# A change to a kernel

A Trainium2 kernel in Tile. Each change is traced through the code before it is run; then its result is given, and at the end why.

## The inputs

From the reference program:

~~~python
D_MODEL = 2048
BATCH = 1
SEQ = 256
DEPTH = 2
DEC_BATCH = 8
DEC_SEQ = 1
PAST_LEN = 2048
PAGE_SIZE = 128
N_MIXERS = 2
N_CONV_LAYERS = (DEPTH + 1) // N_MIXERS
N_HGRN_LAYERS = DEPTH // N_MIXERS
D_CONV = D_MODEL
CONV_WIDTH = 31
HGRN_EXPAND = 128
HGRN_HEADS = D_MODEL // HGRN_EXPAND
HGRN_DK = HGRN_EXPAND
HGRN_DV = D_MODEL // HGRN_HEADS
CHUNK = 64
D_FF = 5632
FFN_WIDTH = 3
EPS = 1e-6
kernel_name = "hybrid_conformer_hgrn2_convffn_step"
_drawn_inputs = setup_inputs
def setup_inputs(seed: int = 0) -> dict:
    key = jax.random.key(seed)
    ks = jax.random.split(key, 32)
    def nrm(k, shape, scale):
        return jax.random.normal(k, shape, dtype=jnp.float32) * scale
    D = D_MODEL
    return {
        'x_prompt': nrm(ks[0], (BATCH, SEQ, D), 1.0),
        'x_sample': nrm(ks[1], (DEC_BATCH, DEC_SEQ, D), 1.0),
        'state_conv': nrm(ks[2], (N_CONV_LAYERS, DEC_BATCH, CONV_WIDTH - 1, D_CONV), 0.5),
        'state_hgrn': nrm(ks[3], (N_HGRN_LAYERS, DEC_BATCH, HGRN_HEADS, HGRN_DK, HGRN_DV), 0.3),
        'state_ffn': nrm(ks[4], (DEPTH, DEC_BATCH, FFN_WIDTH - 1, 2 * D_FF), 1.0),
        'norm_mix': 1.0 + nrm(ks[5], (DEPTH, D), 0.02),
        'norm_ffn': 1.0 + nrm(ks[6], (DEPTH, D), 0.02),
        'norm_final': 1.0 + nrm(ks[7], (D,), 0.02),
        'conv_w_pw1': nrm(ks[8], (N_CONV_LAYERS, D, 2 * D_CONV), D ** -0.5),
        'conv_b_pw1': nrm(ks[9], (N_CONV_LAYERS, 2 * D_CONV), 0.02),
        'conv_w_dw': nrm(ks[10], (N_CONV_LAYERS, CONV_WIDTH, D_CONV), CONV_WIDTH ** -0.5),
        'conv_b_dw': nrm(ks[11], (N_CONV_LAYERS, D_CONV), 0.02),
        'conv_ln_g': 1.0 + nrm(ks[12], (N_CONV_LAYERS, D_CONV), 0.02),
        'conv_ln_b': nrm(ks[13], (N_CONV_LAYERS, D_CONV), 0.02),
        'conv_w_pw2': nrm(ks[14], (N_CONV_LAYERS, D_CONV, D), D_CONV ** -0.5),
        'conv_b_pw2': nrm(ks[15], (N_CONV_LAYERS, D), 0.02),
        'hgrn_w_q': nrm(ks[16], (N_HGRN_LAYERS, D, HGRN_HEADS * HGRN_DK), D ** -0.5),
        'hgrn_w_f': nrm(ks[17], (N_HGRN_LAYERS, D, HGRN_HEADS * HGRN_DK), D ** -0.5),
        'hgrn_w_i': nrm(ks[18], (N_HGRN_LAYERS, D, HGRN_HEADS * HGRN_DV), D ** -0.5),
        'hgrn_w_g': nrm(ks[19], (N_HGRN_LAYERS, D, D), D ** -0.5),
        'hgrn_w_o': nrm(ks[20], (N_HGRN_LAYERS, D, D), D ** -0.5),
        'hgrn_lb_raw': nrm(ks[21], (N_HGRN_LAYERS, HGRN_HEADS * HGRN_DK), 1.0),
        'hgrn_norm_g': 1.0 + nrm(ks[22], (N_HGRN_LAYERS, D), 0.02),
        'ffn_w_up': nrm(ks[23], (DEPTH, D, 2 * D_FF), D ** -0.5),
        'ffn_w_dw': nrm(ks[24], (DEPTH, FFN_WIDTH, 2 * D_FF), FFN_WIDTH ** -0.5),
        'ffn_b_dw': nrm(ks[25], (DEPTH, 2 * D_FF), 0.02),
        'ffn_w_down': nrm(ks[26], (DEPTH, D_FF, D), D_FF ** -0.5),
    }
def setup_inputs(seed=0):
    import zlib
    import numpy as np
    out = dict(_drawn_inputs(seed))
    spreads = {}
    factors = {'norm_final': 7.904,
     'conv_ln_g': 3.535,
     'conv_ln_b': 3.67,
     'hgrn_norm_g': 22.235,
     'ffn_b_dw': 2.981,
     'norm_ffn': 2.761,
     'conv_b_pw2': 4.614}
    for name, (base, spread) in spreads.items():
        noise = np.random.default_rng([zlib.crc32(name.encode()), seed]).standard_normal(out[name].shape)
        drawn = base * np.exp(spread * noise) if base else spread * noise
        out[name] = __import__('jax').numpy.asarray(drawn.astype(out[name].dtype))
    for name, factor in factors.items():
        out[name] = (out[name] * factor).astype(out[name].dtype)
    return out
~~~

## The kernel

This version passes the check below.

~~~python
from contextlib import ExitStack
from itertools import zip_longest
import concourse.bass as bass
import concourse.tile as tile
from concourse import mybir
from concourse._compat import with_exitstack
F32 = mybir.dt.float32
F32R = mybir.dt.float32r
I32 = mybir.dt.int32
AF = mybir.ActivationFunctionType
ALU = mybir.AluOpType
AX = mybir.AxisListType
PSUM = bass.MemoryType.PSUM
DRAM = bass.MemoryType.DRAM
P = 128
D = 2048
KT = D // P
SEQ = 256
NB = 8
T = SEQ + NB
CW = 31
HEADS = 16
DFF = 5632
FT = DFF // P
CHUNKS = 4
FC = FT // CHUNKS
EPS = 1e-6
LV = [0, 1, 2, 4, 8, 16, 32]
_FIELDS = [
    ("norm_mix", 2 * KT), ("lb_raw", KT), ("b_pw1", 2 * KT), ("b_dw", KT), ("ln_g", KT), ("ln_b", KT), ("b_pw2", KT),
    ("norm_ffn", 2 * KT), ("norm_final", KT), ("hgrn_g", KT), ("w_dw", KT * CW),
    ("ffn_w", 2 * 2 * FT * 3), ("ffn_b", 2 * 2 * FT),
]
COL, NPAR = {}, 0
for _n, _w in _FIELDS:
    COL[_n] = NPAR
    NPAR += _w
NATIVE = {("pw1", n) for n in range(2 * KT)} | {("pw2", 0), ("pw2", 1)}
AHEAD = 2
LOADS = 4
GATE_AFTER = (3, 4, 6, 7, 9, 10, 12, 13, 15)
HGRN, _g = [], 0
for _h in range(HEADS):
    HGRN += [("hf", _h), ("hq", _h), ("hi", _h)]
    if _h in GATE_AFTER:
        HGRN.append(("hg", _g))
        _g += 1
HGRN += [("hg", _h) for _h in range(_g, HEADS)]
@with_exitstack
def kernel_body(ctx: ExitStack, tc: tile.TileContext, a: dict):
    nc = tc.nc
    vec, act, pe = nc.vector, nc.scalar, nc.tensor
    ctx.enter_context(tc.manual_schedule(engines={mybir.EngineType.PE, mybir.EngineType.Activation, mybir.EngineType.DVE}))
    cp = ctx.enter_context(tc.tile_pool(name="cp", bufs=1))
    sp = ctx.enter_context(tc.tile_pool(name="sp", bufs=1))
    wp = ctx.enter_context(tc.tile_pool(name="wp", bufs=3))
    ps = ctx.enter_context(tc.tile_pool(name="ps", bufs=5, space=PSUM))
    def bank(name):
        return ps.tile([P, 512], F32, tag="pt", name=name)
    xall = cp.tile([P, KT, T], F32, tag="x", name="x")
    x = [xall[:, k, :] for k in range(KT)]
    par = cp.tile([P, NPAR], F32, tag="par", name="par")
    cst = cp.tile([P, P + len(LV) * 64], F32, tag="cst", name="cst")
    ones = cp.tile([P, P], F32, tag="ones", name="ones")
    vec.memset(ones, 1.0)
    near = COL["w_dw"]
    nc.sync.dma_start(par[:, :near], a["par"][:, :near])
    ident = cst[:, :P]
    def pcol(name, i):
        c = COL[name] + i
        return par[:, c : c + 1]
    order = []
    for i in range(KT):
        order += [("pw1", i), ("pw1", KT + i)]
    order += [("pw2", i) for i in range(KT)]
    def ffn_order(layer):
        ups = [[(f"up{layer}", j) for f in range(c * FC, c * FC + FC) for j in (f, FT + f)] for c in range(CHUNKS)]
        dns = [[(f"dn{layer}", c * KT + n) for n in range(KT)] for c in range(CHUNKS)]
        seq = ups[0]
        for c in range(1, CHUNKS):
            seq = seq + ups[c] + dns[c - 1]
        return seq + dns[-1]
    order += ffn_order(0)
    order += HGRN
    order += [("ho", i) for i in range(KT)]
    order += ffn_order(1)
    raw, parts = {}, {}
    cnt = dict(load=0, hi=0, lo=0, use=0)
    def depth(key):
        return FC if key[0].startswith("dn") else KT
    def load(between=None):
        if cnt["load"] < len(order):
            key = order[cnt["load"]]
            w = wp.tile([P, KT, P], F32, tag="w", name=f"w_{key[0]}_{key[1]}")
            src = a[key[0]][key[1]].rearrange("p (k m) -> p k m", m=P)
            if between is None:
                nc.sync.dma_start(w[:, : depth(key), :], src)
            else:
                for k in range(0, KT, 4):
                    between(k)
                    nc.sync.dma_start(w[:, k : k + 4, :], src[:, k : k + 4, :])
            raw[key] = w
            cnt["load"] += 1
    def split_hi():
        if cnt["hi"] < len(order):
            key = order[cnt["hi"]]
            cnt["hi"] += 1
            if key in NATIVE:
                parts[key] = (raw.pop(key), None)
                return
            kk = depth(key)
            wh = wp.tile([P, KT, P], F32R, tag="wh", name=f"wh_{key[0]}_{key[1]}")
            act.copy(wh[:, :kk, :], raw[key][:, :kk, :])
            parts[key] = (wh, None)
    def split_lo():
        if cnt["lo"] < len(order):
            key = order[cnt["lo"]]
            cnt["lo"] += 1
            if key in NATIVE:
                return
            kk = depth(key)
            wl = wp.tile([P, KT, P], F32R, tag="wl", name=f"wl_{key[0]}_{key[1]}")
            wh = parts[key][0]
            vec.tensor_tensor(out=wl[:, :kk, :], in0=raw.pop(key)[:, :kk, :], in1=wh.bitcast(F32)[:, :kk, :], op=ALU.subtract)
            parts[key] = (wh, wl)
    def upto(what, fn, i):
        while cnt[what] < min(i, len(order)):
            fn()
    todo = [([], [], []) for _ in range(12)]
    def later(slots, fn, last=False, first=False):
        todo[slots][0 if first else 2 if last else 1].append(fn)
    def turn():
        todo.append(([], [], []))
        return todo.pop(0)
    def flush():
        for _ in range(len(todo)):
            for fns in turn():
                for fn in fns:
                    fn()
    def step(pt, ww, k, last, rhs, full):
        wh, wl = ww
        if wl is None:
            pe.matmul(pt[:, :T], wh[:, k, :], full[k], start=(k == 0), stop=last)
            return
        rh, rl = rhs[k]
        pe.matmul(pt[:, :T], wh[:, k, :], rh, start=(k == 0), stop=False)
        pe.matmul(pt[:, :T], wh[:, k, :], rl, start=False, stop=False)
        pe.matmul(pt[:, :T], wl[:, k, :], rh, start=False, stop=last)
    def slot(keys, rhs, full=None, ahead=AHEAD):
        upto("hi", split_hi, cnt["use"] + len(keys))
        upto("lo", split_lo, cnt["use"] + len(keys))
        pts = []
        for key in keys:
            assert order[cnt["use"]] == key, (order[cnt["use"]], key)
            cnt["use"] += 1
            pts.append((bank(f"p_{key[0]}_{key[1]}"), parts.pop(key)))
        upto("load", load, cnt["use"] - 1 + LOADS)
        for k in range(depth(keys[0])):
            for pt, ww in pts:
                step(pt, ww, k, k == depth(keys[0]) - 1, rhs, full)
        begin, early, late = turn()
        for fn in begin:
            fn()
        upto("hi", split_hi, cnt["use"] + ahead)
        for fn in early:
            fn()
        upto("lo", split_lo, cnt["use"] + ahead)
        for fn in late:
            fn()
        return [pt for pt, _ in pts]
    def rsqrt_steps(y, v, t):
        yi = y.bitcast(I32)
        yield vec.tensor_scalar(out=yi, in0=v.bitcast(I32), scalar1=1, scalar2=None, op0=ALU.arith_shift_right)
        yield vec.tensor_scalar(out=yi, in0=yi, scalar1=-1.0, scalar2=float(0x5F3759DF), op0=ALU.mult, op1=ALU.add)
        for _ in range(3):
            yield vec.tensor_tensor(out=t, in0=v, in1=y, op=ALU.mult)
            yield vec.scalar_tensor_tensor(out=t, in0=t, scalar=-0.5, in1=y, op0=ALU.mult, op1=ALU.mult)
            yield vec.scalar_tensor_tensor(out=y, in0=t, scalar=1.5, in1=y, op0=ALU.add, op1=ALU.mult)
    def rsqrt(y, v, t):
        for _ in rsqrt_steps(y, v, t):
            pass
    class Stats:
        def __init__(self, name):
            self.name, self.n = name, 0
            self.y = sp.tile([P, T], F32, tag="rstd", name=f"rstd_{name}", bufs=2)
        def square(self, src):
            sq = sp.tile([P, T], F32, tag="sq", name=f"sq_{self.name}_{self.n}", bufs=3)
            act.activation(sq, src, AF.Square)
            return sq
        def add(self, sq):
            if self.n == 0:
                self.acc = sp.tile([P, T], F32, tag="acc", name=f"acc_{self.name}")
                self.first = sq
            else:
                vec.tensor_tensor(out=self.acc, in0=self.first if self.n == 1 else self.acc, in1=sq, op=ALU.add)
            self.n += 1
        def finish(self, pt=None):
            if pt is None:
                pt = ps.tile([P, 512], F32, tag="st", name=f"st_{self.name}", bufs=1)
                pe.matmul(pt[:, :T], ones, self.acc, start=True, stop=True)
            v = sp.tile([P, T], F32, tag="nv", name=f"nv_{self.name}")
            t = sp.tile([P, T], F32, tag="nt", name=f"nt_{self.name}")
            vec.tensor_scalar(out=v, in0=pt[:, :T], scalar1=1.0 / D, scalar2=EPS, op0=ALU.mult, op1=ALU.add)
            rsqrt(self.y, v, t)
    def high(k, src, name, scale=None, h=None):
        if h is None:
            h = sp.tile([P, T], F32R, tag=f"h{k}", name=f"h_{name}_{k}")
        if scale is None:
            act.copy(h, src)
        else:
            act.activation(h, src, AF.Identity, scale=scale)
        return h
    def low(k, src, h, name, scale=None, lo=None):
        if lo is None:
            lo = sp.tile([P, T], F32R, tag=f"l{k}", name=f"l_{name}_{k}")
        if scale is None:
            vec.tensor_tensor(out=lo, in0=src, in1=h.bitcast(F32), op=ALU.subtract)
        else:
            vec.scalar_tensor_tensor(out=lo, in0=src, scalar=scale, in1=h.bitcast(F32), op0=ALU.mult, op1=ALU.subtract)
        return h, lo
    def residual(n, pt, st, hl, name, scale, bias=None):
        hold = {}
        def add():
            if bias is None:
                vec.tensor_tensor(out=x[n], in0=x[n], in1=pt[:, :T], op=ALU.add)
            else:
                vec.scalar_tensor_tensor(out=x[n], in0=pt[:, :T], scalar=bias, in1=x[n], op0=ALU.add, op1=ALU.add)
            if st is not None:
                hold["sq"] = st.square(x[n])
            if hl is not None:
                hl.append(high(n, x[n], name, scale(n)))
        def rest():
            if hl is not None:
                hl[n] = low(n, x[n], hl[n], name, scale(n))
            if st is not None:
                st.add(hold["sq"])
        later(0, add)
        later(0, rest, last=True)
    lb = cp.tile([P, KT], F32, tag="lb", name="lb")
    lbc = cp.tile([P, KT], F32, tag="lbc", name="lbc")
    def lower_bounds():
        r = par[:, COL["lb_raw"] : COL["lb_raw"] + KT].unsqueeze(2)
        e = cp.tile([P, KT, 1], F32, tag="e", name="e")
        vec.tensor_reduce(out=lb, in_=r, axis=AX.X, op=ALU.max)
        vec.tensor_tensor(out=e, in0=r, in1=lb.unsqueeze(2), op=ALU.subtract)
        act.activation(e, e, AF.Exp)
        vec.tensor_reduce(out=lb, in_=e, axis=AX.X, op=ALU.add)
        vec.reciprocal(lb, lb)
        vec.tensor_tensor(out=e, in0=e, in1=lb.unsqueeze(2), op=ALU.mult)
        vec.tensor_tensor(out=lb, in0=e[:, :, 0], in1=e[:, :, 0], op=ALU.subtract)
        vec.tensor_scalar(out=lbc, in0=lb, scalar1=-1.0, scalar2=1.0, op0=ALU.mult, op1=ALU.add)
    with ExitStack() as ph:
        gp = ph.enter_context(tc.tile_pool(name="gp", bufs=1))
        cstate = gp.tile([P, KT, CW - 1, NB], F32, tag="cstate", name="cstate")
        lower_bounds()
        load(lambda k: nc.sync.dma_start(xall[:, k : k + 4, :], a["x"][:, k : k + 4, :]))
        upto("load", load, 2)
        nc.sync.dma_start(par[:, near:], a["par"][:, near:])
        upto("load", load, 3)
        nc.sync.dma_start(cstate, a["cs"])
        st = Stats("mix0")
        xr = []
        for k in range(KT):
            sq = st.square(x[k])
            t = sp.tile([P, T], F32, tag=f"h{k}", name=f"xr{k}")
            vec.tensor_scalar(out=t, in0=x[k], scalar1=pcol("norm_mix", k), scalar2=None, op0=ALU.mult)
            st.add(sq)
            xr.append(t)
        csum = gp.tile([P, KT, NB], F32, tag="csum", name="csum")
        ulast = gp.tile([P, KT, CW - 1 + NB], F32, tag="ulast", name="ulast")
        wall = par[:, COL["w_dw"] : COL["w_dw"] + KT * CW].rearrange("p (k j) -> p k j", j=CW)
        def conv_state():
            vec.tensor_tensor(out=cstate, in0=cstate, in1=wall[:, :, : CW - 1].unsqueeze(3).to_broadcast((P, KT, CW - 1, NB)),
                              op=ALU.mult)
            vec.tensor_reduce(out=csum, in_=cstate.rearrange("p k j b -> p k b j"), axis=AX.X, op=ALU.add)
        NM = 4
        c, m = [], {}
        def square(i):
            sq = m["sq", i] = sp.tile([P, T], F32, tag="sq", name=f"sq_ln_{i}", bufs=3)
            act.activation(sq, c[i], AF.Square)
        def summed(i):
            sq = m.pop(("sq", i))
            if i == 0:
                m["d"] = gp.tile([P, T], F32, tag="dsum", name="dsum")
                m["q"] = gp.tile([P, T], F32, tag="qsum", name="qsum")
                vec.tensor_copy(m["d"], c[i])
                vec.tensor_copy(m["q"], sq)
            else:
                vec.tensor_tensor(out=m["d"], in0=m["d"], in1=c[i], op=ALU.add)
                vec.tensor_tensor(out=m["q"], in0=m["q"], in1=sq, op=ALU.add)
        def sigmoid(i, pg):
            sg = m["sg", i] = gp.tile([P, T], F32, tag="sg", name=f"sg{i}", bufs=2)
            if i == 0:
                vec.tensor_tensor(out=sg, in0=pg[:, :T], in1=st.y, op=ALU.mult)
                pg = sg
            act.activation(sg, pg[:, :T], AF.Sigmoid, bias=pcol("b_pw1", KT + i))
        def glu(i, pa):
            sg = m.pop(("sg", i))
            u = gp.tile([P, T], F32, tag="u", name=f"u{i}", bufs=3)
            if i == 0:
                vec.tensor_tensor(out=u, in0=pa[:, :T], in1=st.y, op=ALU.mult)
                pa = u
            vec.scalar_tensor_tensor(out=u, in0=pa[:, :T], scalar=pcol("b_pw1", i), in1=sg, op0=ALU.add, op1=ALU.mult)
            m[i] = u
            ci = gp.tile([P, T], F32, tag=f"c{i}", name=f"c{i}")
            c.append(ci)
            act.activation(ci, u, AF.Identity, scale=pcol("w_dw", i * CW + CW - 1), bias=pcol("b_dw", i))
            act.copy(ulast[:, i, :], u[:, SEQ - CW + 1 :])
        def taps(i, lo, hi):
            u, ci = m[i], c[i]
            if hi == CW - 1:
                part = m["part", i] = gp.tile([P, T], F32, tag="part", name=f"part{i}", bufs=2)
                w = pcol("w_dw", i * CW + CW - 2)
                if i <= NM:
                    vec.memset(part[:, :1], 0.0)
                    vec.tensor_scalar(out=part[:, 1:SEQ], in0=u[:, : SEQ - 1], scalar1=w, scalar2=None, op0=ALU.mult)
                    vec.tensor_copy(part[:, SEQ:], csum[:, i, :])
                else:
                    m0 = m["m0"]
                    vec.scalar_tensor_tensor(out=part[:, 1:SEQ], in0=u[:, : SEQ - 1], scalar=w, in1=m0[:, 1:SEQ],
                                             op0=ALU.mult, op1=ALU.subtract)
                    vec.tensor_scalar(out=part[:, :1], in0=m0[:, :1], scalar1=-1.0, scalar2=None, op0=ALU.mult)
                    vec.tensor_tensor(out=part[:, SEQ:], in0=csum[:, i, :], in1=m0[:, SEQ:], op=ALU.subtract)
                hi -= 1
            for j in range(hi - 1, lo - 1, -1):
                d = CW - 1 - j
                dst = ci if d % 2 == 0 else m["part", i]
                vec.scalar_tensor_tensor(out=dst[:, d:SEQ], in0=u[:, : SEQ - d], scalar=pcol("w_dw", i * CW + j),
                                         in1=dst[:, d:SEQ], op0=ALU.mult, op1=ALU.add)
            if lo == 0:
                vec.tensor_tensor(out=ci, in0=ci, in1=m.pop(("part", i)), op=ALU.add)
                if i > NM:
                    square(i)
        def gathered(i):
            ci = c[i]
            if i == 1:
                m["s"] = sp.tile([P, T], F32, tag="acc", name="s0")
                vec.tensor_tensor(out=m["s"], in0=c[0], in1=c[1], op=ALU.add)
            elif 1 < i < NM:
                vec.tensor_tensor(out=m["s"], in0=m["s"], in1=ci, op=ALU.add)
            if i == NM - 1:
                later(0, centre, last=True)
            if i > NM:
                summed(i)
        def centre():
            pm = ps.tile([P, 512], F32, tag="st", name="pm0", bufs=1)
            pe.matmul(pm[:, :T], ones, m["s"], start=True, stop=True)
            m["m0"] = gp.tile([P, T], F32, tag="m0", name="m0")
            act.mul(m["m0"], pm[:, :T], 1.0 / (NM * P))
        def catch_up():
            for j in range(NM + 1):
                vec.tensor_tensor(out=c[j], in0=c[j], in1=m["m0"], op=ALU.subtract)
                square(j)
                if j > 0:
                    summed(j - 1)
            summed(NM)
        xg = []
        def normalise():
            st.finish()
            for k in range(KT):
                g = gp.tile([P, T], F32, tag=f"xg{k}", name=f"xg{k}")
                vec.tensor_tensor(out=g, in0=xr[k], in1=st.y, op=ALU.mult)
                xg.append(g)
        later(0, normalise, last=True)
        later(2, conv_state, last=True)
        for i in range(KT):
            first = i == 0
            if i == 1:
                nc.sync.dma_start(cst, a["cst"])
                nc.sync.dma_start(a["o_conv_old"], a["cs"][:, :, 1:, :])
            pa, = slot([("pw1", i)], None, xr if first else xg)
            pg, = slot([("pw1", KT + i)], None, xr if first else xg, ahead=AHEAD if i < KT - 1 else 0)
            later(0, lambda i=i, pg=pg: sigmoid(i, pg), first=True)
            later(0, lambda i=i, pa=pa: glu(i, pa))
            later(0, lambda i=i: taps(i, 16, 30), last=True)
            later(1, lambda i=i: taps(i, 3, 16))
            later(2, lambda i=i: taps(i, 0, 3))
            later(2, lambda i=i: gathered(i), last=True)
            if i == NM:
                later(2, catch_up, last=True)
        flush()
        nc.sync.dma_start(a["o_conv_new"], ulast)
        upto("load", load, cnt["use"] + 3)
        upto("hi", split_hi, cnt["use"] + 3)
        mu = gp.tile([P, T], F32, tag="mu", name="mu")
        var = sp.tile([P, T], F32, tag="nv", name="var")
        tmp = sp.tile([P, T], F32, tag="nt", name="tmp")
        rl = sp.tile([P, T], F32, tag="rstd", name="rstd_ln", bufs=2)
        p1 = ps.tile([P, 512], F32, tag="st", name="p_mu", bufs=1)
        pe.matmul(p1[:, :T], ones, m["d"], start=True, stop=True)
        p2 = bank("p_var")
        pe.matmul(p2[:, :T], ones, m["q"], start=True, stop=True)
        act.mul(mu, p1[:, :T], 1.0 / D)
        vec.tensor_tensor(out=tmp, in0=mu, in1=mu, op=ALU.mult)
        vec.tensor_scalar(out=var, in0=p2[:, :T], scalar1=1.0 / D, scalar2=EPS, op0=ALU.mult, op1=ALU.add)
        vec.tensor_tensor(out=var, in0=var, in1=tmp, op=ALU.subtract)
        rsqrt(rl, var, tmp)
        hl = []
        lows = gp.tile([P, KT, T], F32R, tag="cstate", name="lows")
        for i in range(KT):
            vec.tensor_tensor(out=c[i], in0=c[i], in1=mu, op=ALU.subtract)
            vec.tensor_tensor(out=c[i], in0=c[i], in1=rl, op=ALU.mult)
            act.activation(c[i], c[i], AF.Silu, scale=pcol("ln_g", i), bias=pcol("ln_b", i))
            hl.append(high(i, c[i], "ln", h=gp.tile([P, T], F32R, tag=f"xg{i}", name=f"h_ln_{i}")))
        def lowers():
            upto("lo", split_lo, cnt["use"] + 1)
            for i in range(KT):
                hl[i] = low(i, c[i], hl[i], "ln", lo=lows[:, i, :])
        later(0, lowers)
        st = Stats("ffn0")
        nxt = []
        groups = [[0, 1]] + [[n] for n in range(2, KT)]
        for g in groups:
            pts = slot([("pw2", n) for n in g], hl, c)
            for n, pt in zip(g, pts):
                residual(n, pt, st, nxt, "ffn0", lambda k: pcol("norm_ffn", k), pcol("b_pw2", n))
        flush()
        hl = nxt
    def conv_ffn(layer, hl, rs, scale):
        rstd = rs.y
        with ExitStack() as ph:
            fp = ph.enter_context(tc.tile_pool(name="fp", bufs=2))
            f1 = ph.enter_context(tc.tile_pool(name="f1", bufs=1))
            old = [f1.tile([P, 2 * FT, NB], F32, tag=f"old{r}", name=f"old{layer}_{r}") for r in range(2)]
            pre = f1.tile([P, 2 * FT, NB], F32, tag="pre", name=f"pre{layer}")
            new = f1.tile([P, 2 * FT, 2 + NB], F32, tag="new", name=f"new{layer}")
            wv = par[:, COL["ffn_w"] + layer * 2 * FT * 3 : COL["ffn_w"] + (layer + 1) * 2 * FT * 3].rearrange(
                "p (j r) -> p j r", r=3)
            for r in range(2):
                nc.sync.dma_start(old[r], a["fs"][layer, r])
            nc.sync.dma_start(a["o_ffn_old"][layer], old[1])
            def state():
                vec.tensor_tensor(out=pre, in0=old[0], in1=wv[:, :, 0:1].to_broadcast((P, 2 * FT, NB)), op=ALU.mult)
                vec.tensor_tensor(out=old[0], in0=old[1], in1=wv[:, :, 1:2].to_broadcast((P, 2 * FT, NB)), op=ALU.mult)
                vec.tensor_tensor(out=pre, in0=pre, in1=old[0], op=ALU.add)
            later(0, rs.finish, last=True)
            later(0, state, last=True)
            def half(j, which):
                pt, = slot([(f"up{layer}", j)], hl)
                h = fp.tile([P, T], F32, tag="h" + which, name=f"H{layer}_{j}")
                cc = fp.tile([P, T], F32, tag="c" + which, name=f"C{layer}_{j}")
                def evac():
                    vec.tensor_tensor(out=h, in0=pt[:, :T], in1=rstd, op=ALU.mult)
                    act.activation(cc, h, AF.Identity, scale=wv[:, j, 2:3], bias=pcol("ffn_b", layer * 2 * FT + j))
                    act.copy(new[:, j, :], h[:, SEQ - 2 :])
                def conv():
                    for d in (1, 2):
                        vec.scalar_tensor_tensor(out=cc[:, d:SEQ], in0=h[:, : SEQ - d], scalar=wv[:, j, 2 - d : 3 - d],
                                                 in1=cc[:, d:SEQ], op0=ALU.mult, op1=ALU.add)
                    vec.tensor_tensor(out=cc[:, SEQ:], in0=cc[:, SEQ:], in1=pre[:, j, :], op=ALU.add)
                later(0, evac)
                later(1, conv)
                return cc
            def up(f):
                gh = fp.tile([P, T], F32R, tag="gh", name=f"gh{layer}_{f}", bufs=2 * FC)
                gl = fp.tile([P, T], F32R, tag="gl", name=f"gl{layer}_{f}", bufs=2 * FC)
                cg = half(f, "g")
                later(1, lambda: act.activation(cg, cg, AF.Silu))
                cu = half(FT + f, "u")
                def gate():
                    vec.tensor_tensor(out=cu, in0=cg, in1=cu, op=ALU.mult)
                    act.copy(gh, cu)
                later(1, gate)
                later(1, lambda: vec.tensor_tensor(out=gl, in0=cu, in1=gh.bitcast(F32), op=ALU.subtract), last=True)
                return gh, gl
            st = Stats(f"after{layer}")
            nxt = None if scale is None else []
            def down(ch, g):
                end = ch == CHUNKS - 1
                for n in range(KT):
                    pt, = slot([(f"dn{layer}", ch * KT + n)], g)
                    residual(n, pt, st if end else None, nxt if end else None, f"after{layer}", scale)
            prev = None
            for ch in range(CHUNKS):
                g = [up(f) for f in range(ch * FC, ch * FC + FC)]
                if prev is not None:
                    down(ch - 1, prev)
                if ch == CHUNKS - 1:
                    nc.sync.dma_start(a["o_ffn_new"][layer], new)
                prev = g
            down(CHUNKS - 1, prev)
            flush()
            return nxt, st
    hl, st = conv_ffn(0, hl, st, lambda k: pcol("norm_mix", KT + k))
    with ExitStack() as ph:
        hp = ph.enter_context(tc.tile_pool(name="hp", bufs=2))
        h1 = ph.enter_context(tc.tile_pool(name="h1", bufs=1))
        dp = ph.enter_context(tc.tile_pool(name="dp", bufs=2, space=DRAM))
        rstd = st.y
        later(0, st.finish, last=True)
        mask = cst[:, P:].rearrange("p (o n) -> p o n", o=1).to_broadcast((P, 2, len(LV) * 64))
        AT = [h1.tile([P, 2, P], F32, tag=f"AT{i}", name=f"AT{i}") for i in range(2)]
        for t in AT:
            vec.memset(t[64:, :, :64], 0.0)
        gss = h1.tile([P, HEADS, NB], F32, tag="gss", name="gss")
        o2 = h1.tile([P, HEADS, T], F32, tag="o2", name="o2")
        G = {}
        for i in range(8):
            g = G[1 << i] = h1.tile([P, 2, P >> i, 2], F32, tag=f"G{1 << i}", name=f"G{1 << i}")
            vec.memset(g, 1.0)
        def gated_by(b):
            at = G[b][:, 0, 0, 1:]
            n = SEQ // (2 * b)
            return bass.AP(at.tensor, at.offset, [at.ap[0], [2, n], [2 * n - 1, 2]])
        heads = [dict() for _ in range(HEADS)]
        def normal(pt, tag, name):
            z = hp.tile([P, T], F32, tag=tag, name=name)
            vec.tensor_tensor(out=z, in0=pt[:, :T], in1=rstd, op=ALU.mult)
            return z
        def forget(h, pt):
            d = heads[h]
            d["sm"] = hp.tile([P, NB, P], F32, tag="sm", name=f"sm{h}")
            nc.sync.dma_start(d["sm"], a["hs"][h].rearrange("p (b v) -> p b v", b=NB))
            z = normal(pt, "z", f"zf{h}")
            d["qk"] = hp.tile([P, 3, T], F32, tag="qk", name=f"qk{h}")
            k = d["qk"][:, 2, :]
            fs = d["fs"] = hp.tile([P, NB], F32, tag="fs", name=f"fs{h}")
            act.activation(k, z, AF.Sigmoid, scale=-1.0)
            act.activation(z, z, AF.Sigmoid)
            act.activation(k, k, AF.Identity, scale=lbc[:, h : h + 1])
            act.activation(gated_by(1), z[:, :SEQ].rearrange("p (n s) -> p n s", s=2), AF.Identity,
                           scale=lbc[:, h : h + 1], bias=lb[:, h : h + 1])
            act.activation(fs, z[:, SEQ:], AF.Identity, scale=lbc[:, h : h + 1], bias=lb[:, h : h + 1])
        def query(h, pt):
            d = heads[h]
            z = d["zq"] = normal(pt, "z", f"zq{h}")
            act.activation(d["qk"][:, 0, :], z, AF.Sigmoid)
        def doubling(h, lo, hi):
            d = heads[h]
            if lo == 1:
                qk = d["qk"]
                q = qk[:, 0, :]
                vec.tensor_tensor(out=q, in0=d.pop("zq"), in1=q, op=ALU.mult)
                two = lambda t: t[:, :SEQ].rearrange("p (n s) -> p n s", s=2)
                vec.tensor_tensor(out=two(qk[:, 1, :]), in0=two(q), in1=gated_by(1), op=ALU.mult)
                d["R"] = {1: qk[:, 1:3, :]}
            R = d["R"]
            b = lo
            while b < hi:
                n = SEQ // (2 * b)
                g = G[b]
                if 2 * b < SEQ:
                    vec.tensor_tensor(out=gated_by(2 * b), in0=g[:, 0, :, 1].rearrange("p (n s) -> p n s", s=2),
                                      in1=g[:, 1, :, 0].rearrange("p (n s) -> p n s", s=2), op=ALU.mult)
                    R[2 * b] = h1.tile([P, 2, T], F32, tag=f"R{2 * b}", name=f"R{2 * b}_{h}")
                    old, new = (t[:, :, :SEQ].rearrange("p r (n m) -> p r n m", m=b) for t in (R[b], R[2 * b]))
                    vec.tensor_tensor(out=new, in0=old, op=ALU.mult,
                                      in1=g.rearrange("p r n s -> p r (n s)").unsqueeze(3).to_broadcast((P, 2, 2 * n, b)))
                else:
                    K = d["K"] = h1.tile([P, P], F32, tag="K", name=f"K_{h}")
                    vec.tensor_scalar(out=K, in0=R[b][:, 1, :b], scalar1=g[:, 1, 0, 0:1], scalar2=None, op0=ALU.mult)
                b *= 2
        def value(h, pt):
            d = heads[h]
            d["v"] = normal(pt, "v", f"v{h}")
        def flip(h):
            d = heads[h]
            v = d["v"]
            pv = d["pv"] = bank(f"pv{h}")
            for i in range(2):
                pe.transpose(pv[:, i * P : (i + 1) * P], v[:, i * P : (i + 1) * P], ident)
            pe.transpose(pv[:NB, 2 * P : 3 * P], v[:, SEQ:], ident)
        def rows(h):
            d = heads[h]
            pv = d.pop("pv")
            vs = hp.tile([NB, P], F32, tag="vs", name=f"vs{h}", bufs=1)
            act.copy(vs, pv[:NB, 2 * P : 3 * P])
            V = d["V"] = hp.tile([P, 2, P], F32, tag="V", name=f"V{h}", bufs=1)
            act.copy(V, pv[:, : 2 * P].rearrange("p (i v) -> p i v", i=2))
            vd = dp.tile([NB, P], F32, tag="vd", name=f"vd{h}")
            nc.sync.dma_start(vd, vs)
            vb = d["vb"] = hp.tile([P, NB, P], F32, tag="vb", name=f"vb{h}", bufs=1)
            nc.sync.dma_start(vb, vd.rearrange("b v -> (b v)").partition_broadcast(P).rearrange("p (b v) -> p b v", b=NB))
        def scores(h):
            d = heads[h]
            R, qk, K = d["R"], d["qk"], d["K"]
            pl = d["pl"] = ps.tile([P, 2, 512], F32, tag="pl", name=f"pl{h}", bufs=1)
            for l, b in enumerate(LV):
                for hf in range(2):
                    for i in range(2):
                        s = (2 * hf + i) * 64
                        key, query = (qk[:, 2, :], qk[:, 0, :]) if b == 0 else (R[b][:, 1, :], R[b][:, 0, :])
                        pe.matmul(pl[i * 64 : i * 64 + 64, hf, l * 64 : (l + 1) * 64], key[:, s : s + 64], query[:, s : s + 64],
                                  start=True, stop=True)
            pa = d["pa"] = bank(f"pa{h}")
            pe.matmul(pa[:, :P], R[128][:, 1, :P], R[128][:, 0, P:SEQ], start=True, stop=True)
            for hf in range(2):
                s = hf * P
                pe.matmul(pa[:64, P + hf * 64 : P + (hf + 1) * 64], R[64][:, 1, s : s + 64], R[64][:, 0, s + 64 : s + P],
                          start=True, stop=True)
            for i, k in enumerate((K, R[128][:, 1, P:SEQ])):
                pe.transpose(pa[:, (2 + i) * P : (3 + i) * P], k, ident)
        def select(h):
            d = heads[h]
            pa, pl, W = d.pop("pa"), d.pop("pl"), AT[h % 2]
            Kt = d["Kt"] = hp.tile([P, 2, P], F32, tag="Kt", name=f"Kt{h}", bufs=1)
            act.copy(Kt, pa[:, 2 * P :].rearrange("p (i k) -> p i k", i=2))
            act.copy(W[:64, :, 64:], pa[:64, P : 2 * P].rearrange("p (o t) -> p o t", o=2))
            A1 = d["A1"] = hp.tile([P, P], F32, tag="A1", name=f"A1_{h}", bufs=1)
            act.copy(A1, pa[:, :P])
            vec.tensor_tensor(out=pl[:, :, : len(LV) * 64], in0=pl[:, :, : len(LV) * 64], in1=mask, op=ALU.mult)
            lm = pl[:, :, : len(LV) * 64].rearrange("p o (l t) -> p o t l", t=64)
            for i in range(2):
                r = slice(i * 64, i * 64 + 64)
                vec.tensor_reduce(out=W[r, :, r], in_=lm[r], axis=AX.X, op=ALU.add)
        def decay(h):
            d = heads[h]
            fs, sm = d["fs"], d["sm"]
            d["qks"] = hp.tile([P, 2, NB], F32, tag="qks", name=f"qks{h}")
            act.copy(d["qks"], d["qk"][:, 0:3:2, SEQ:])
            for b in range(NB):
                act.activation(sm[:, b, :], sm[:, b, :], AF.Identity, scale=fs[:, b : b + 1])
        def sample_state(h):
            d = heads[h]
            k, sm, vb = d["qks"][:, 1, :], d["sm"], d["vb"]
            for b in range(NB):
                yield vec.scalar_tensor_tensor(out=sm[:, b, :], in0=vb[:, b, :], scalar=k[:, b : b + 1], in1=sm[:, b, :],
                                               op0=ALU.mult, op1=ALU.add)
            nc.sync.dma_start(a["o_hs"][h].rearrange("p (b v) -> p b v", b=NB), sm)
        def outputs(h):
            d = heads[h]
            Kt, V, A1, W = d["Kt"], d["V"], d["A1"], AT[h % 2]
            po = d["po"] = bank(f"po{h}")
            pe.matmul(po[:, 2 * P : 3 * P], Kt[:, 0, :], V[:, 0, :], start=True, stop=False)
            pe.matmul(po[:, 2 * P : 3 * P], Kt[:, 1, :], V[:, 1, :], start=False, stop=True)
            pe.matmul(po[:, P : 2 * P], A1, V[:, 0, :], start=True, stop=False)
            pe.matmul(po[:, P : 2 * P], W[:, 1, :], V[:, 1, :], start=False, stop=True)
            pe.matmul(po[:, :P], W[:, 0, :], V[:, 0, :], start=True, stop=True)
        def sample_outputs(h):
            d = heads[h]
            q, sm, pos = d["qks"][:, 0, :], d["sm"], m["pos"]
            for b in range(NB):
                pe.matmul(pos[:, h * NB + b : h * NB + b + 1], sm[:, b, :], q[:, b : b + 1], start=True, stop=True)
        def squares(h):
            d = heads[h]
            po = d["po"]
            junk = hp.tile([P, P], F32, tag="junk", name=f"junk{h}", bufs=1)
            ss = d["ss"] = hp.tile([P, 2], F32, tag="ss", name=f"ss{h}")
            for i in range(2):
                act.activation(junk, po[:, i * P : (i + 1) * P], AF.Square, accum_out=ss[:, i : i + 1])
            So = hp.tile([P, P], F32, tag="So", name=f"So{h}")
            act.copy(So, po[:, 2 * P : 3 * P])
            nc.sync.dma_start(a["o_hp"][h], So)
        def head_norm(h):
            d = heads[h]
            ss = d["ss"]
            tt = hp.tile([P, 2], F32, tag="tt", name=f"tt{h}")
            d["rr"] = hp.tile([P, 2], F32, tag="rr", name=f"rr{h}")
            vec.tensor_scalar(out=ss, in0=ss, scalar1=1.0 / P, scalar2=EPS, op0=ALU.mult, op1=ALU.add)
            yield from rsqrt_steps(d["rr"], ss, tt)
        def sample_state_and_norm(h):
            for _ in zip_longest(sample_state(h), head_norm(h)):
                pass
        def normed(h):
            d = heads[h]
            po, rr = d.pop("po"), d["rr"]
            on = d["on"] = hp.tile([P, 2, P], F32, tag="on", name=f"on{h}", bufs=1)
            for i in range(2):
                act.activation(on[:, i, :], po[:, i * P : (i + 1) * P], AF.Identity, scale=rr[:, i : i + 1])
        def flop(h):
            d = heads[h]
            on = d["on"]
            pt = d["pot"] = bank(f"pot{h}")
            for i in range(2):
                pe.transpose(pt[:, i * P : (i + 1) * P], on[:, i, :], ident)
        def columns(h):
            act.copy(o2[:, h, :SEQ], heads[h].pop("pot")[:, :SEQ])
            heads[h]["done"] = True
        def gates(h, pt):
            z = heads[h]["zg"] = normal(pt, "z", f"zg{h}")
            s = heads[h]["gs"] = hp.tile([P, T], F32, tag="gsig", name=f"gsig{h}", bufs=2)
            act.activation(s, z, AF.Sigmoid)
        def gated(h):
            assert heads[h]["done"]
            z, s = heads[h]["zg"], heads[h]["gs"]
            vec.scalar_tensor_tensor(out=s, in0=z, scalar=pcol("hgrn_g", h), in1=s, op0=ALU.mult, op1=ALU.mult)
            heads[h]["gated"] = True
            vec.tensor_copy(gss[:, h, :], s[:, SEQ:])
            vec.tensor_tensor(out=o2[:, h, :SEQ], in0=o2[:, h, :SEQ], in1=s[:, :SEQ], op=ALU.mult)
        def sample_squares(lo, hi):
            sq = m["sq"] = hp.tile([P, HEADS * NB], F32, tag="junk", name=f"sample_sq{lo}", bufs=1)
            act.activation(sq[:, lo * NB : hi * NB], m["pos"][:, lo * NB : hi * NB], AF.Square)
        def sample_sum(lo, hi):
            m["ps"] = bank(f"p_so{lo}")
            pe.matmul(m["ps"][:, lo * NB : hi * NB], ones, m["sq"][:, lo * NB : hi * NB], start=True, stop=True)
        def sample_norm(lo, hi):
            c = slice(lo * NB, hi * NB)
            two = hp.tile([P, 2, HEADS * NB], F32, tag="V", name=f"sample_two{lo}", bufs=1)
            r, v = two[:, 0, c], two[:, 1, c]
            vec.tensor_scalar(out=v, in0=m["ps"][:, c], scalar1=1.0 / P, scalar2=EPS, op0=ALU.mult, op1=ALU.add)
            rsqrt(r, v, m["sq"][:, c])
            vec.tensor_tensor(out=o2[:, lo:hi, SEQ:], in0=m["pos"][:, c].rearrange("p (h b) -> p h b", b=NB),
                              in1=r.rearrange("p (h b) -> p h b", b=NB), op=ALU.mult)
        ohl = []
        def parted(last):
            lo, hi = len(ohl), last + 1
            assert all(heads[h]["gated"] for h in range(lo, hi))
            if lo == 0:
                m["his"], m["los"] = [], [h1.tile([P, T], F32R, tag="G1", name="l_o_G")]
                for i in range(1, 8):
                    t = h1.tile([P, 2, T], F32R, tag=f"R{1 << i}", name=f"h_o_{i}")
                    m["his"] += [t[:, j, :] for j in range(2)]
                m["his"] += [hp.tile([P, T], F32R, tag="v", name=f"h_o_v{i}") for i in range(2)]
                for t, n in ("qk", 2), ("sm", 2), ("vb", 1):
                    for i in range(n):
                        t3 = hp.tile([P, 3, T], F32R, tag=t, name=f"l_o_{t}{i}", bufs=n)
                        m["los"] += [t3[:, j, :] for j in range(3)]
            vec.tensor_tensor(out=o2[:, lo:hi, SEQ:], in0=o2[:, lo:hi, SEQ:], in1=gss[:, lo:hi, :], op=ALU.mult)
            for h in range(lo, hi):
                ohl.append(high(h, o2[:, h, :], "o", h=m["his"][h]))
            for h in range(lo, hi):
                ohl[h] = low(h, o2[:, h, :], ohl[h], "o", lo=m["los"][h])
        for name, h in HGRN:
            pt, = slot([(name, h)], hl)
            if (name, h) == ("hf", 0):
                m["pos"] = ps.tile([P, 512], F32, tag="st", name="pos", bufs=1)
            if name == "hf":
                later(0, lambda h=h, pt=pt: forget(h, pt), first=h > 0)
            elif name == "hq":
                later(0, lambda h=h, pt=pt: query(h, pt), first=True)
                later(0, lambda h=h: doubling(h, 1, 4), last=True)
            elif name == "hi":
                end = h == HEADS - 1
                later(0, lambda h=h, pt=pt: value(h, pt), first=True)
                later(0, lambda h=h: doubling(h, 4, SEQ))
                later(1, lambda h=h: flip(h), last=True)
                later(1, lambda h=h: scores(h), last=True)
                later(2, lambda h=h: rows(h), first=True)
                later(2, lambda h=h: select(h))
                later(3, lambda h=h: decay(h))
                later(3, lambda h=h: outputs(h), last=True)
                later(4, lambda h=h: squares(h), first=True)
                later(4, lambda h=h: sample_state_and_norm(h))
                later(4 if end else 5, lambda h=h: sample_outputs(h), last=True)
                later(5, lambda h=h: normed(h), first=end)
                later(5 if end else 6, lambda h=h: flop(h), last=True)
                later(6 if end else 7, lambda h=h: columns(h), first=True)
                if end:
                    for at, lo, hi in (3, 0, HEADS - 1), (5, HEADS - 1, HEADS):
                        later(at, lambda lo=lo, hi=hi: sample_squares(lo, hi), first=True)
                        later(at, lambda lo=lo, hi=hi: sample_sum(lo, hi), last=True)
                        later(at + 1, lambda lo=lo, hi=hi: sample_norm(lo, hi), first=True)
                    for at, i in (4, 5), (5, 9), (6, 12), (7, 14), (8, 15):
                        later(at, lambda i=i: parted(i), last=True)
            else:
                later(0, lambda h=h, pt=pt: gates(h, pt), first=True)
                later(0, lambda h=h: gated(h))
        flush()
        hl = ohl
        st = Stats("ffn1")
        nxt = []
        for k in range(KT):
            pt, = slot([("ho", k)], hl)
            residual(k, pt, st, nxt, "ffn1", lambda k: pcol("norm_ffn", KT + k))
        flush()
        hl = nxt
    _, st = conv_ffn(1, hl, st, None)
    st.finish()
    for k in range(KT):
        vec.scalar_tensor_tensor(out=x[k], in0=x[k], scalar=pcol("norm_final", k), in1=st.y, op0=ALU.mult, op1=ALU.mult)
        if k % 4 == 3:
            nc.sync.dma_start(a["o_y"][:, k - 3 : k + 1, :], xall[:, k - 3 : k + 1, :])
_OUT_SHAPES = {
    "o_y": (P, KT, T),
    "o_conv_old": (P, KT, CW - 2, NB),
    "o_conv_new": (P, KT, CW - 1 + NB),
    "o_hp": (HEADS, P, P),
    "o_hs": (HEADS, P, NB * P),
    "o_ffn_old": (2, P, 2 * FT, NB),
    "o_ffn_new": (2, P, 2 * FT, 2 + NB),
}
def _layout(inputs):
    import numpy as np
    g = {n: np.asarray(v) for n, v in inputs.items()}
    def tiles(w):
        k, n = w.shape
        return np.ascontiguousarray(w.reshape(k // P, P, n // P, P).transpose(2, 1, 0, 3)).reshape(n // P, P, k)
    def chans(v):
        v = v.reshape(-1, P)
        return v.T
    m = {}
    xs = np.concatenate([g["x_prompt"][0], g["x_sample"][:, 0]], axis=0)
    m["x"] = np.ascontiguousarray(xs.T.reshape(KT, P, T).transpose(1, 0, 2))
    m["cs"] = np.ascontiguousarray(g["state_conv"][0].transpose(2, 1, 0).reshape(KT, P, CW - 1, NB).transpose(1, 0, 2, 3))
    m["hs"] = np.ascontiguousarray(g["state_hgrn"][0].transpose(1, 2, 0, 3)).reshape(HEADS, P, NB * P)
    m["fs"] = np.ascontiguousarray(g["state_ffn"].transpose(0, 2, 3, 1).reshape(2, 2, 2 * FT, P, NB).transpose(0, 1, 3, 2, 4))
    m["pw1"] = tiles(g["conv_w_pw1"][0])
    m["pw2"] = tiles(g["conv_w_pw2"][0])
    for n in "qfig":
        m["h" + n] = tiles(g["hgrn_w_" + n][0])
    m["ho"] = tiles(g["hgrn_w_o"][0])
    for i in range(2):
        m[f"up{i}"] = tiles(g["ffn_w_up"][i])
        w = g["ffn_w_down"][i].reshape(CHUNKS, FC, P, KT, P).transpose(0, 3, 2, 1, 4)
        m[f"dn{i}"] = np.ascontiguousarray(w).reshape(CHUNKS * KT, P, FC * P)
    cols = {
        "w_dw": g["conv_w_dw"][0].T.reshape(KT, P, CW).transpose(1, 0, 2).reshape(P, KT * CW),
        "b_pw1": chans(g["conv_b_pw1"]), "b_dw": chans(g["conv_b_dw"]), "ln_g": chans(g["conv_ln_g"]),
        "ln_b": chans(g["conv_ln_b"]), "b_pw2": chans(g["conv_b_pw2"]), "norm_mix": chans(g["norm_mix"]),
        "norm_ffn": chans(g["norm_ffn"]), "norm_final": chans(g["norm_final"]), "hgrn_g": chans(g["hgrn_norm_g"]),
        "lb_raw": chans(g["hgrn_lb_raw"]),
        "ffn_w": g["ffn_w_dw"].transpose(0, 2, 1).reshape(2, 2 * FT, P, 3).transpose(2, 0, 1, 3).reshape(P, -1),
        "ffn_b": chans(g["ffn_b_dw"]),
    }
    m["par"] = np.ascontiguousarray(np.concatenate([cols[n] for n, _ in _FIELDS], axis=1))
    s, t = np.arange(64)[:, None], np.arange(64)[None, :]
    mask = [s == t] + [(s // (2 * v) == t // (2 * v)) & ((s // v) % 2 == 0) & ((t // v) % 2 == 1) for v in LV[1:]]
    mask = np.stack(mask, 1).reshape(64, -1)
    m["cst"] = np.concatenate([np.eye(P), np.concatenate([mask, mask], 0)], axis=1).astype(np.float32)
    return m
def _unpack(r):
    import numpy as np
    y = r["o_y"].transpose(2, 1, 0).reshape(T, D)
    new = r["o_conv_new"].transpose(2, 1, 0).reshape(CW - 1 + NB, D)
    cold = r["o_conv_old"].transpose(3, 2, 1, 0).reshape(NB, CW - 2, D)
    fnew = r["o_ffn_new"].transpose(0, 3, 2, 1).reshape(2, 2 + NB, 2 * DFF)
    fold = r["o_ffn_old"].transpose(0, 3, 2, 1).reshape(2, NB, 2 * DFF)
    out = (
        y[:SEQ][None],
        y[SEQ:][:, None],
        new[: CW - 1][None, None],
        r["o_hp"][None, None],
        fnew[:, None, :2],
        np.concatenate([cold, new[CW - 1 :][:, None]], axis=1)[None],
        r["o_hs"].reshape(HEADS, P, NB, P).transpose(2, 0, 1, 3)[None],
        np.stack([fold, fnew[:, 2:]], axis=2),
    )
    return tuple(np.ascontiguousarray(o) for o in out)
def kernel(**inputs):
    import concourse.bacc as _bacc
    from concourse.bass_utils import run_bass_kernel_spmd as _run
    nc = _bacc.Bacc("TRN2", target_bir_lowering=False, num_devices=1)
    arrays = {f"in_{n}": v for n, v in _layout(inputs).items()}
    aps = {n[3:]: nc.dram_tensor(n, v.shape, mybir.dt.from_np(v.dtype), kind="ExternalInput").ap() for n, v in arrays.items()}
    for n, shape in _OUT_SHAPES.items():
        aps[n] = nc.dram_tensor(n, shape, F32, kind="ExternalOutput").ap()
    with tile.TileContext(nc) as tc:
        kernel_body(tc, aps)
    r = _run(nc, [arrays], core_ids=[0])
    return _unpack(r.results[0])
~~~

## The check

Each version is built for the chip and then run in the instruction-level simulator with its race detector on. The run must end, and the outputs must be finite and agree with the reference within bounds. A version can fail by a data race, a semaphore race, a deadlock, NaN or inf, wrong values, a read of memory that it has not written, or a refusal by the build. The simulator fills memory that was never written with NaN and refuses most reads of bytes that still belong to an earlier tile. Tile gives a tile its slot at its first write; tiles of one tag take their slots in the order in which the code first writes them, while other ready work may be reordered; a deadlock over slots is found when the kernel is built.

## Change 1, to the kernel above

~~~diff
--- before.py
+++ after.py
@@ -720,7 +720,6 @@
                 later(0, lambda h=h, pt=pt: query(h, pt), first=True)
                 later(0, lambda h=h: doubling(h, 1, 4), last=True)
             elif name == "hi":
-                end = h == HEADS - 1
                 later(0, lambda h=h, pt=pt: value(h, pt), first=True)
                 later(0, lambda h=h: doubling(h, 4, SEQ))
                 later(1, lambda h=h: flip(h), last=True)
@@ -731,15 +730,15 @@
                 later(3, lambda h=h: outputs(h), last=True)
                 later(4, lambda h=h: squares(h), first=True)
                 later(4, lambda h=h: sample_state_and_norm(h))
-                later(4 if end else 5, lambda h=h: sample_outputs(h), last=True)
-                later(5, lambda h=h: normed(h), first=end)
-                later(5 if end else 6, lambda h=h: flop(h), last=True)
-                later(6 if end else 7, lambda h=h: columns(h), first=True)
-                if end:
-                    for at, lo, hi in (3, 0, HEADS - 1), (5, HEADS - 1, HEADS):
+                later(5, lambda h=h: sample_outputs(h), last=True)
+                later(5, lambda h=h: normed(h))
+                later(6, lambda h=h: flop(h), last=True)
+                later(7, lambda h=h: columns(h), first=True)
+                if h == HEADS - 1:
+                    for at, lo, hi in (3, 0, HEADS - 1), (6, HEADS - 1, HEADS):
                         later(at, lambda lo=lo, hi=hi: sample_squares(lo, hi), first=True)
                         later(at, lambda lo=lo, hi=hi: sample_sum(lo, hi), last=True)
-                        later(at + 1, lambda lo=lo, hi=hi: sample_norm(lo, hi), first=True)
+                        later(at + 1, lambda lo=lo, hi=hi: sample_norm(lo, hi))
                     for at, i in (4, 5), (5, 9), (6, 12), (7, 14), (8, 15):
                         later(at, lambda i=i: parted(i), last=True)
             else:
~~~

### Trace

1. The diff, in order.
 - Hunk 1 drops `end = h == HEADS - 1`. No buffer is touched.
 - Hunk 2a: head 15's `sample_outputs` goes from turn 4 to 5 (PSUM tag "st", tile `pos`; SBUF tag "sm"; `qks`).
 - Hunk 2b: head 15's `normed` stays at 5 but leaves the begin list for the middle one (`po`, `rr`, tag "on").
 - Hunk 2c: head 15's `flop` goes 5 to 6 and `columns` 6 to 7 (tag "pt", `o2`).
 - Hunk 2d: the second `sample_squares`/`sample_sum` goes from 5 to 6 (tags "junk", "pt").
 - Hunk 2e: both `sample_norm` calls leave the begin list for the middle one, at turn 4 and at turn 7 (tags "V" and "junk", `m["ps"]`, `o2`).

2. The turns. `slot` pops its turn before the loop body calls `later`, so after ("hi",15) index 0 is the turn inside the next slot. GATE_AFTER has nine entries, the last being 15, so gates 0 to 8 are interleaved and hg8 follows hi15. Then come hg9 to hg15. Call the turns T0 (in hg8) to T7 (in hg15); T8 is the first turn of `flush`. `gates(j)` and `gated(j)` for j from 8 to 15 run in T(j-7). Head 14's index 0 is in hf15, so its index k is T(k-3): `sample_outputs(14)` is T2, `flop(14)` T3 and `columns(14)` T4.

3. Do the asserts hold? `gated(15)` runs in T8 and `columns(15)` in T7, so "done" is set. `gated(14)` is T7 against `columns(14)` in T4. For `parted`: T4 needs gates up to 5, T5 up to 9 (T2), T6 up to 12 (T5), T7 up to 14 (T7, middle list before last list) and T8 up to 15 (T8, middle before last). All of them hold.

4. Is `pos` complete when squared? `sample_squares(0, 15)` opens T3, and columns 0 to 119 are finished by `sample_outputs(14)` in T2. `sample_squares(15, 16)` opens T6, and columns 120 to 127 come from `sample_outputs(15)` in T5's last list. `sample_norm(15, 16)` in T7 writes `o2[:, 15:16, SEQ:]` before `parted(15)` in T8. `sample_norm(0, 15)` in T4's middle list precedes `parted(5)` in T4's last list. The values have producers in order.

5. Does the later `sample_outputs(15)` collide with the reuse of "sm"? `m["los"]` index 0 is G1, 1 to 6 are the two qk tiles, 7 to 9 sm0, 10 to 12 sm1 and 13 to 15 vb. sm0 takes head 14's slot, whose last PE read is in T2. sm1 takes head 15's slot and is first written for index 10, in `parted(12)` at T6, after the PE reads of T5. vb is first written in `parted(14)` for index 13, at T7, after `sample_state(15)` in T4. These close.

6. PSUM tag "pt" has 5 slots. At T6, `pot15` and `p_so15` are live beside hg14's result and soon hg15's: four tiles. `po15` is finished by T5. The tag does not run out. "st" still holds only `pos`, and the next "st" tile comes in the FFN.

7. Tag "V", bufs=1: `sample_two0` is first written in T4, when V15's last reader is `outputs(15)` in T3's last list on PE. That reader needs `Kt`, `A1` and `W` from T2, so nothing of T4 holds it up.

8. Tag "junk", bufs=1. Its users near the end, in code order, are
 - `sample_sq0`, first written at T3 by `act.activation(sq[:, lo * NB : hi * NB], ...)`;
 - `junk15`, first written at T4 by `squares(15)`: `act.activation(junk, po[...], AF.Square, accum_out=ss[:, i : i + 1])`;
 - `sample_sq15` at T6.
 Is `sample_sq0` finished before `junk15` wants the slot? Its last users are not only the matmul of `sample_sum` in T3. `sample_norm` calls `rsqrt(r, v, m["sq"][:, c])`, so the tile is the scratch `t`, which DVE writes and reads three times over. At T4 `m["sq"]` is still `sample_sq0`, since the next assignment is in T6. The slot is therefore released only by the DVE instructions of `sample_norm(0, 15)`.

9. Did that already hold before the change? Yes: in T4's begin list `squares(15)` was appended first and `sample_norm(0, 15)` after it. ACT waited for DVE, but DVE met `sample_norm` at the head of its T4 work, needing only `m["ps"]` from T3 and V's slot. DVE never waited on `squares(15)` before it, so the wait resolved.

10. The new T4 middle list. Head 15 appends `sample_state_and_norm(15)` with `later(4, ...)`, and only afterwards does the `if h == HEADS - 1` block append `sample_norm(0, 15)` to the same list. On DVE the order is now `sample_state_and_norm(15)`, then `sample_norm(0, 15)`, then `gated(11)`.

11. What does `sample_state_and_norm(15)` need? `zip_longest` draws first from `sample_state` (one `scalar_tensor_tensor` on `sm`) and then from `head_norm`, whose first line is `vec.tensor_scalar(out=ss, in0=ss, ...)`. `ss` for head 15 is written by the `accum_out` of `squares(15)` on ACT. So DVE stands at this instruction until both ACT squares have run.

12. The ring, for head 15:
 - ACT `squares(15)` needs the single "junk" slot, held by `sample_sq0`.
 - Releasing `sample_sq0` needs the DVE `rsqrt` steps of `sample_norm(0, 15)`.
 - Those come on DVE after `head_norm(15)`.
 - `head_norm(15)` needs `ss` from `squares(15)`.
 Can the scheduler step around it? `tc.manual_schedule(engines={PE, Activation, DVE})` names both engines, so their instructions keep the code's order, and tiles of one tag are first written in code order. The Trainium skill's VectorE page also calls the Vector queue one in-order queue. No second "junk" slot exists: both `hp.tile` calls pass `bufs=1`.

13. Is there an earlier instance? For heads below 15 the "junk" slot goes from one `squares` to the next with only ACT writes, so no DVE user holds it. `squares(14)` is in T1, before `sample_sq0`. At T6 `sample_sq15` follows `junk15`, used by ACT only. At T7 no other "junk" tile is asked for after `sample_sq15`. The cycle is at T4 alone.

14. Weighing. The moved `sample_outputs`, `normed`, `flop`, `columns` and second statistics all keep their producers and slots. Moving the first `sample_norm` behind `sample_state_and_norm(15)` closes a cycle between ACT and DVE over the one "junk" slot. It does not depend on timing, and being a wait over a slot it should be found when the kernel is built, before any value is computed. The forecast is a deadlock.

Verdict before the run: it deadlocks (chance of passing: 4 in 100).

### Result

The version deadlocked.

~~~text
DeadlockException: Deadlock detected!
Tile junk15_17178 (needed by I-17180, InstActivation from kernel.py::640) is waiting for a slot of tag 'junk' of pool 'hp' (bufs=1); all of that tag's slots are held by sample_sq0_17092.
Tile w_ho_1_17344 (needed by I-17345, InstDMACopy from kernel.py::97) is waiting for a slot of tag 'w' of pool 'wp' (bufs=3); all of that tag's slots are held by w_hg_14_17042, w_hg_15_17127, w_ho_0_17262.
If the tiles on a line above must be live at the same time, raise bufs= for their tag or give some of them another tag.
  line 836, in kernel: with tile.TileContext(nc) as tc:
~~~

## Trying a fix

Step 12 names this ring: `junk15_17178` waits for the one `junk` slot (bufs=1), held by `sample_sq0_17092`. The second line, `w_ho_1_17344` behind three held `w` slots, is likely only backlog. `sample_norm` must again precede `head_norm(15)` on DVE, so its line returns to the begin list.

~~~diff
--- before.py
+++ after.py
@@ -739,5 +739,5 @@
                         later(at, lambda lo=lo, hi=hi: sample_squares(lo, hi), first=True)
                         later(at, lambda lo=lo, hi=hi: sample_sum(lo, hi), last=True)
-                        later(at + 1, lambda lo=lo, hi=hi: sample_norm(lo, hi))
+                        later(at + 1, lambda lo=lo, hi=hi: sample_norm(lo, hi), first=True)
                     for at, i in (4, 5), (5, 9), (6, 12), (7, 14), (8, 15):
                         later(at, lambda i=i: parted(i), last=True)
~~~

At T4 DVE reaches `sample_norm(0, 15)` before it needs `ss`, so `sample_sq0` is released and `squares(15)` can run. At T7 `sample_norm(15, 16)` needs only the sum of T6. At most four `pt` tiles overlap at T6 and T7, the `sm` slot is first rewritten at T6 after the reads of T5, and no buffer grows. The remaining risk is a fault in the other moved calls that the deadlock hid; their recount shows none. Chance of passing: 95 in 100.

The patched version passed the check.

The pass confirms that `first=True` breaks the cycle. It cures the fault, but gives up the middle-list place of both `sample_norm` calls; the second was not tested alone, and nothing ran on a chip. A scratch tile of its own for `rsqrt` would be another place to mend. "needs only the sum of T6" is false: `sample_norm(15, 16)` also reads `m["pos"]` and takes the "V" slot.

## Why change 1 failed

The rule is that an in-order engine must not meet an instruction that waits for a result which another engine can make only once it has a slot, before the work that frees that slot. It comes from `tc.manual_schedule` on DVE together with `bufs=1`. Before the change, `first=True` put the `rsqrt` scratch use ahead of `head_norm(15)` on DVE, so the slot came free.

On a chip. The build stops while the instructions are being ordered, so no program exists and nothing reaches a chip.

The trace in hindsight. Steps 8, 10 and 11 and the ring of step 12 decided the case and hold: the slot stays held through the `rsqrt` scratch use, and `head_norm(15)` stood before that use on DVE. The second line of the message is a consequence: ACT stalls in T4 before the `split_hi` that would take the hg14 weights. Two side remarks are wrong. Step 9 says that `sample_norm` needed only `m["ps"]` and V's slot, but it also reads `m["pos"]` and writes `m["sq"]`; columns 0 to 119 of `pos`, which it reads, were finished in T2, so the order does not change. Step 12 names the wrong page for the one in-order queue: it is the Trainium skill's page on DVE scalar operands, raw-bit mode, write accounting and state across instructions. The asserts of step 3 run while the kernel body is traced, and the deadlock was found after that, on leaving `tile.TileContext`, so the first build had already met them. It stopped before it could test steps 4 to 7; the pass of the patched version agrees with them, except that `sample_norm(0, 15)` is there in the begin list of T4, where step 4 had it in the middle list. No second fault showed.

To carry over. When a deferred step moves between the ordered lists of a manually scheduled kernel, list the tiles it reads or uses as scratch for whose slots a later tile of the tag waits. Check that no instruction now ahead of it on that engine needs a result that another engine makes only after getting such a slot.
